# A change to a kernel

A Trainium2 kernel in Tile. Each change is traced through the code before it is run; then its result is given, and at the end why.

## The inputs

From the reference program:

~~~python
D_MODEL = 1024
BATCH = 1
SEQ = 1024
DEPTH = 1
CHUNK = 64
N_META = 16
Q_BLOCK = 128
D_MIX = D_MODEL
FOX_HEADS = 8
FOX_HEAD_DIM = 64
FOX_WIDTH = FOX_HEADS * FOX_HEAD_DIM
HG_HEADS = 4
HG_EXPAND = 128
HG_HEAD_V = (D_MIX - FOX_WIDTH) // HG_HEADS
HG_K = HG_HEADS * HG_EXPAND
HG_V = HG_HEADS * HG_HEAD_V
D_FF = -(-8 * D_MODEL // (3 * 256)) * 256
EPS = 1e-6
MASK_VALUE = -1e30
LOG_F_MIN = -30.0
IN_SIZES = (FOX_WIDTH, FOX_WIDTH, FOX_WIDTH, FOX_HEADS, HG_K, HG_K, HG_V, HG_V)
IN_COLS = sum(IN_SIZES)
kernel_name = "hymba_fox_hgrn2_hybrid_trunk"
_drawn_inputs = setup_inputs
def setup_inputs(seed: int = 0) -> dict:
    key = jax.random.key(seed)
    ks = jax.random.split(key, 14)
    nrm = lambda k, shape, s: jax.random.normal(k, shape, jnp.float32) * s
    return {
        "x": nrm(ks[0], (BATCH, SEQ, D_MODEL), 1.0),
        "meta": nrm(ks[1], (N_META, D_MODEL), 1.0),
        "norm_mix_w": 1.0 + nrm(ks[2], (DEPTH, D_MODEL), 0.02),
        "w_in": nrm(ks[3], (DEPTH, D_MODEL, IN_COLS), D_MODEL ** -0.5),
        "fox_f_bias": 2.0 + nrm(ks[4], (DEPTH, FOX_HEADS), 0.5),
        "hgrn_lb_raw": nrm(ks[5], (DEPTH, HG_K), 1.0),
        "hgrn_norm_w": 1.0 + nrm(ks[6], (DEPTH, HG_HEAD_V), 0.02),
        "w_out": nrm(ks[7], (DEPTH, D_MIX, D_MODEL), D_MIX ** -0.5),
        "norm_ffn_w": 1.0 + nrm(ks[8], (DEPTH, D_MODEL), 0.02),
        "w_ffn_gate": nrm(ks[9], (DEPTH, D_MODEL, D_FF), D_MODEL ** -0.5),
        "w_ffn_up": nrm(ks[10], (DEPTH, D_MODEL, D_FF), D_MODEL ** -0.5),
        "w_ffn_down": nrm(ks[11], (DEPTH, D_FF, D_MODEL), D_FF ** -0.5),
        "norm_final_w": 1.0 + nrm(ks[12], (D_MODEL,), 0.02),
    }
def setup_inputs(seed=0):
    import zlib
    import numpy as np
    out = dict(_drawn_inputs(seed))
    spreads = {}
    factors = {'meta': 3.198,
     'norm_mix_w': 3.728,
     'hgrn_norm_w': 6.38,
     'norm_ffn_w': 12.284,
     'norm_final_w': 8.34}
    for name, (base, spread) in spreads.items():
        noise = np.random.default_rng([zlib.crc32(name.encode()), seed]).standard_normal(out[name].shape)
        drawn = base * np.exp(spread * noise) if base else spread * noise
        out[name] = __import__('jax').numpy.asarray(drawn.astype(out[name].dtype))
    for name, factor in factors.items():
        out[name] = (out[name] * factor).astype(out[name].dtype)
    return out
~~~

## The kernel

This version passes the check below.

~~~python
from contextlib import ExitStack
import concourse.bass as bass
import concourse.tile as tile
from concourse import mybir
from concourse._compat import with_exitstack
from concourse.masks import make_identity
F32 = mybir.dt.float32
F32R = mybir.dt.float32r
I32 = mybir.dt.int32
AF = mybir.ActivationFunctionType
ALU = mybir.AluOpType
AX = mybir.AxisListType
PSUM = bass.MemoryType.PSUM
DRAM = bass.MemoryType.DRAM
P = 128
D = 1024
KT = D // P
META = 16
SEQ = 1024
L = META + SEQ
NT = SEQ // P
HEADS = 8
HD = 64
HGH = 4
DFF = 2816
FT = DFF // P
EPS = 1e-6
BIG = 1e30
ECLAMP = 2.0 ** 60
HF_MIN = -41.0
DIRECT = 0
ORDER = (0, 1, 4, 2, 5, 3, 6, 7)
XJ = 0
WO1 = (4, 5, 6, 7)
WO2 = (0, 1, 2, 3)
WTAGS = ("w_st", "w_st", "w_hi", "w_lo")
WARM = 12
LOG_F_MIN = -30.0
C_FQ, C_FK, C_FV, C_FF, C_HQ, C_HF, C_HI, C_HG = 0, 512, 1024, 1536, 1544, 2056, 2568, 3080
def f32(ap):
    return ap.bitcast(F32)
@with_exitstack
def hybrid_trunk(
    ctx: ExitStack,
    tc: tile.TileContext,
    x: bass.AP,
    meta: bass.AP,
    norm_mix_w: bass.AP,
    w_in: bass.AP,
    fox_f_bias: bass.AP,
    hgrn_lb_raw: bass.AP,
    hgrn_norm_w: bass.AP,
    w_out: bass.AP,
    norm_ffn_w: bass.AP,
    w_ffn_gate: bass.AP,
    w_ffn_up: bass.AP,
    w_ffn_down: bass.AP,
    norm_final_w: bass.AP,
    out: bass.AP,
):
    nc = tc.nc
    vec, act, pool, pe, sync = nc.vector, nc.scalar, nc.gpsimd, nc.tensor, nc.sync
    act.preload_act_table_set("natural_log_exp_and_others")
    dram = ctx.enter_context(tc.tile_pool(name="dram", bufs=1, space=DRAM))
    v_dram = dram.tile([NT + 1, P, HEADS, P], F32, name="v_dram")
    hv_dram = dram.tile([NT + 1, P, HGH * P], F32, name="hv_dram")
    nl_dram = dram.tile([HEADS, L], F32, name="nl_dram")
    mix_dram = dram.tile([KT, P, SEQ], F32, name="mix_dram")
    QN = ("A11", "A12", "A22", "S1", "S2", "S3", "S4")
    h_q = {n: [dram.tile([2, P, 512], F32, name=f"{n}_{d}") for d in range((FT // 2 + 1) // 2)] for n in QN}
    h_dram = dram.tile([NT, P, D], F32, name="h_dram")
    left = lambda name, bufs=1: tc.tile_pool(name=name, bufs=bufs, side="left")
    right = lambda name, bufs=1: tc.tile_pool(name=name, bufs=bufs, side="right")
    w2h_pool, norm_pool = right("w2h"), right("norm", 2)
    w2h, npool = w2h_pool.__enter__(), norm_pool.__enter__()
    xm = npool.tile([P, D], F32, name="xt", tag="xt", bufs=3)
    sync.dma_start(out=xm[:META], in_=meta)
    wb = npool.tile([P, D], F32, name="wb", bufs=1)
    sync.dma_start(out=wb, in_=norm_mix_w[0, :].partition_broadcast(P))
    const = ctx.enter_context(left("const"))
    ident = const.tile([P, P], F32, name="ident")
    make_identity(nc, ident)
    zero = const.tile([P, P], F32, name="zero")
    pool.memset(zero, 0.0)
    small = ctx.enter_context(left("small", 4))
    def rstd(ss, n, rows, width):
        v = small.tile([P, 8], F32, name="rs_v", tag="rs_v")[:rows, :width]
        y = small.tile([P, 8], F32, name="rs_y", tag="rs_y")[:rows, :width]
        t = small.tile([P, 8], F32, name="rs_t", tag="rs_t")[:rows, :width]
        vec.tensor_scalar(v, ss, 1.0 / n, EPS, ALU.mult, ALU.add)
        act.activation(y, v, AF.Ln)
        act.activation(y, y, AF.Exp, scale=-0.5)
        vec.tensor_mul(t, y, y)
        vec.tensor_mul(t, t, v)
        vec.tensor_scalar(t, t, -0.5, 1.5, ALU.mult, ALU.add)
        vec.tensor_mul(y, y, t)
        return y
    w1 = ctx.enter_context(left("w1", 2))
    uT_pool = left("uT")
    uT = uT_pool.__enter__()
    u = (uT.tile([P, KT, L], F32R, name="u_hi"), uT.tile([P, KT, L], F32R, name="u_lo"))
    psg = ctx.enter_context(tc.tile_pool(name="psg", bufs=2, space=PSUM))
    ps_pool = tc.tile_pool(name="ps", bufs=2, space=PSUM)
    ps = ps_pool.__enter__()
    def bank(tag, bufs=None):
        return (psg if tag in ("g", "o") else ps).tile([P, 512], F32, name=tag, tag=tag, **({"bufs": bufs} if bufs else {}))
    dense = lambda: bank("dense", 3)
    hold = []
    def later(ins):
        for h_ in hold:
            after(ins, h_)
        return ins
    def split(hi, lo, src, engine=None):
        later(act.copy(hi, src))
        return later((engine or vec).tensor_sub(lo, src, f32(hi)))
    def norm_transpose(u, xt, rows, wb, xn_pool, col):
        xn = xn_pool.tile([P, D], F32, name="xn", tag="xn")
        junk = xn
        ss = small.tile([P, 1], F32, name="ss", tag="ss")
        act.activation(junk[:rows], xt[:rows], AF.Square, accum_out=ss[:rows])
        r = rstd(ss[:rows], D, rows, 1)
        vec.scalar_tensor_tensor(xn[:rows], xt[:rows], r, wb[:rows], ALU.mult, ALU.mult)
        for g in range(2):
            pt = bank("tr")
            p3 = pt.rearrange("p (k t) -> p k t", t=P)
            for k in range(4):
                pe.transpose(p3[:, k, :rows], xn[:rows, (4 * g + k) * P:(4 * g + k + 1) * P], ident[:rows, :rows])
            hi = u[0][:, 4 * g:4 * g + 4, col:col + rows]
            act.copy(hi, p3[:, :, :rows])
            vec.tensor_sub(u[1][:, 4 * g:4 * g + 4, col:col + rows], p3[:, :, :rows], f32(hi))
    def load_m(c0, wsrc, engine=None):
        st = w1.tile([P, KT, P], F32, name="w_st", tag="w_st")
        sync.dma_start(out=st, in_=wsrc.rearrange("(k p) c -> p k c", p=P)[:, :, c0:c0 + P])
        hi = w1.tile([P, KT, P], F32R, name="w_hi", tag="w_hi")
        lo = w1.tile([P, KT, P], F32R, name="w_lo", tag="w_lo")
        split(hi, lo, st, engine)
        return hi, lo
    def after(ins, other):
        tc.add_manual_dep(ins.ins, other.ins.name,
                          mybir.DependencyInfo(mybir.DependencyClass.NoSync, mybir.DependencyReason.DATA), reason="order")
    def mm3(o, ah, al, bh, bl, first=True, last=True, skip=False):
        pe.matmul(o, lhsT=ah, rhs=bh, start=first, stop=False, skip_group_check=skip)
        pe.matmul(o, lhsT=ah, rhs=bl, start=False, stop=False, skip_group_check=skip)
        pe.matmul(o, lhsT=al, rhs=bh, start=False, stop=last, skip_group_check=skip)
    def form1(u, w, c0, n):
        o = dense()
        hi, lo = w
        for k in range(KT):
            mm3(o[:, :n], hi[:, k, :], lo[:, k, :], u[0][:, k, c0:c0 + n], u[1][:, k, c0:c0 + n], k == 0, k == KT - 1)
        return o[:, :n]
    FULL = ((0, 348), (348, 346), (694, 346))
    REAL = ((META, 512), (META + 512, 512))
    def load_w2(pool_, c0, n, name, tags=("w_st",) * 4, between=None):
        res = []
        for j in range(4):
            st = w1.tile([P, 2, n], F32, name="w_st", tag=tags[j])
            sync.dma_start(out=st, in_=w_in[0, j * 256:(j + 1) * 256, c0:c0 + n].rearrange("(k p) c -> p k c", p=P))
            hi = pool_.tile([P, 2, n], F32R, name=f"{name}h{j}", bufs=1)
            lo = pool_.tile([P, 2, n], F32R, name=f"{name}l{j}", bufs=1)
            if between:
                between(j)
            split(hi, lo, st)
            res.append((hi, lo))
        return res
    def form2(w, col, c0, n, rows=P):
        o = dense()
        for k in range(KT):
            wh, wl = w[k // 2]
            mm3(o[:rows, :n], u[0][:, k, col:col + rows], u[1][:, k, col:col + rows],
                wh[:, k % 2, c0:c0 + n], wl[:, k % 2, c0:c0 + n], k == 0, k == KT - 1)
        return o
    TILES = [(NT, META, 0)] + [(t, P, META + t * P) for t in range(NT)]
    with ExitStack() as norm_ctx:
        norm_ctx.callback(w2h_pool.__exit__, None, None, None)
        norm_ctx.callback(norm_pool.__exit__, None, None, None)
        whi = None
        def hi_tile(slot, rows, col):
            o = form2(whi, col, 0, 512, rows)
            hvt = npool.tile([P, HGH * P], F32, name="hvt", tag="hvt")
            act.copy(hvt[:rows], o[:rows])
            sync.dma_start(out=hv_dram[slot, :rows], in_=hvt[:rows])
        xts = {0: xm}
        def load_x(i):
            xts[i] = npool.tile([P, D], F32, name="xt", tag="xt", bufs=3)
            sync.dma_start(out=xts[i], in_=x[0, TILES[i][0] * P:(TILES[i][0] + 1) * P, :])
        for i, (slot, rows, col) in enumerate(TILES):
            if i == 0:
                wu = bank("o", 1)
                for _ in range(WARM):
                    pe.matmul(wu[:, :P], lhsT=zero, rhs=zero, start=True, stop=True)
                whi = load_w2(w2h, C_HI, 512, "whi", WTAGS, lambda j: load_x(1) if j == XJ else None)
            else:
                if i not in xts:
                    load_x(i)
            xt = xts[i]
            norm_transpose(u, xt, rows, wb, npool, col)
            if i:
                hi_tile(*TILES[i - 1])
        hi_tile(*TILES[-1])
    fbias = const.tile([P, HEADS], F32, name="fbias")
    sync.dma_start(out=fbias, in_=fox_f_bias[0, :].partition_broadcast(P))
    lbraw = const.tile([P, HGH], F32, name="lbraw")
    sync.dma_start(out=lbraw, in_=hgrn_lb_raw[0, :].rearrange("(h p) -> p h", p=P))
    hnw = const.tile([P, 1], F32, name="hnw")
    sync.dma_start(out=hnw, in_=hgrn_norm_w[0, :].rearrange("(p o) -> p o", o=1))
    lbe = const.tile([P, HGH], F32, name="lbe")
    vec.tensor_sub(lbe, lbraw, lbraw)
    act.activation(lbe, lbe, AF.Exp)
    lbs = const.tile([P, HGH], F32, name="lbs")
    vec.reciprocal(lbs, lbe)
    vec.tensor_mul(lbs, lbs, lbe)
    lb = const.tile([P, HGH], F32, name="lb")
    vec.tensor_sub(lb, lbs, lbs)
    omlb = const.tile([P, HGH], F32, name="omlb")
    vec.tensor_scalar(omlb, lb, -1.0, 1.0, ALU.mult, ALU.add)
    lnomlb = const.tile([P, HGH], F32, name="lnomlb")
    act.activation(lnomlb, omlb, AF.Ln)
    fv_pool = left("fv", 2)
    fv = fv_pool.__enter__()
    hg_pool = right("hg", 2)
    hg = hg_pool.__enter__()
    def keep(t, pattern, base, cm):
        pool.affine_select(out=t, in_=t, pattern=pattern, compare_op=ALU.is_ge, fill=0.0, base=base, channel_multiplier=cm)
    mbase = hg.tile([P, P], F32, name="mbase", bufs=1)
    pool.memset(mbase, 1.0)
    mb3 = mbase.rearrange("p (a b) -> p a b", b=4)
    keep(mb3, [[4, 32], [1, 4]], 0, -1)
    keep(mb3, [[-4, 32], [0, 4]], 0, 1)
    mlev = {}
    for lev in (4, 8, 16):
        m = hg.tile([P, 256], F32, name=f"mlev{lev}", bufs=1)
        pool.memset(m, 1.0)
        m4 = m.rearrange("p (c a b) -> p c a b", c=4, b=lev)
        keep(m4, [[0, 4], [-2 * lev, 64 // lev], [0, lev]], 0, 1)
        keep(m4, [[0, 4], [2 * lev, 64 // lev], [0, lev]], lev - 1, -1)
        mlev[lev] = m.bitcast(I32).rearrange("p (a b) -> p a b", b=lev)
    reset4 = hg.tile([P, 512], F32, name="reset4", bufs=1)
    pool.memset(reset4, 1.0)
    pool.memset(reset4.rearrange("p (a b) -> p a b", b=4)[:, :, 0:1], 0.0)
    def fox_v(wv, z, tiles):
        for slot, rows, col in tiles:
            oa = form2(wv, col, 0, 256, rows)
            ob = form2(wv, col, 256, 264, rows)
            vt = fv.tile([P, HEADS, P], F32R, name="vt", tag="vt")
            for g, o in ((0, oa), (1, ob)):
                src = o[:rows, 0:256].rearrange("p (h d) -> p h d", d=HD)
                act.copy(vt[:rows, 4 * g:4 * g + 4, 0:HD], src)
                vec.tensor_sub(vt[:rows, 4 * g:4 * g + 4, HD:P], src, f32(vt[:rows, 4 * g:4 * g + 4, 0:HD]))
            sync.dma_start(out=v_dram[slot, :rows], in_=f32(vt[:rows]))
            vec.tensor_add(z[:rows, slot, :], ob[:rows, 256:264], fbias[:rows])
    def fox_gates(z):
        az = fv.tile([P, NT + 1, HEADS], F32, name="az", bufs=1)
        act.activation(az, z, AF.Abs)
        act.activation(az, az, AF.Exp, scale=-1.0)
        act.activation(az, az, AF.Ln, bias=1.0)
        vec.tensor_scalar(z, z, 0.0, None, ALU.min)
        vec.tensor_sub(z, z, az)
        nlT = fv.tile([HEADS, L], F32, name="nlT", tag="vt")
        for (dst, slots) in ((0, (NT,)), (META, (0, 1, 2, 3)), (META + 512, (4, 5, 6, 7))):
            pt = bank("tr")
            rows = META if slots[0] == NT else P
            for j, s in enumerate(slots):
                pe.transpose(pt[:HEADS, j * P:j * P + rows], z[:rows, s, :], ident[:rows, :rows])
            act.copy(nlT[:, dst:dst + rows * len(slots)], pt[:HEADS, :rows * len(slots)])
        resetg = fv.tile([HEADS, L], F32, name="resetg", tag="vt")
        pool.memset(resetg, 1.0)
        for g in range(1, 4):
            pool.memset(resetg[:, META + 256 * g:META + 256 * g + 1], 0.0)
        vec.tensor_tensor_scan(nlT, resetg, nlT, 0.0, ALU.mult, ALU.add)
        sync.dma_start(out=nl_dram, in_=nlT)
    def hgrn_proj(h):
        g = hg.tile([P, L], F32, name="hg_g", tag="hg_g")
        nk = hg.tile([P, L], F32, name="hg_n", tag="hg_n")
        w = load_m(C_HF + h * P, w_in[0])
        for c0, n in FULL:
            o = form1(u, w, c0, n)
            xs = hg.tile([P, 512], F32, name="gx", tag="gx", bufs=1)[:, :n]
            e = hg.tile([P, 512], F32, name="ge", tag="ge")[:, :n]
            l = hg.tile([P, 512], F32, name="gs", tag="gs")[:, :n]
            gc = g[:, c0:c0 + n]
            vec.tensor_scalar(xs, o, HF_MIN, None, ALU.max)
            act.activation(e, xs, AF.Exp, scale=-1.0)
            act.activation(l, e, AF.Ln, bias=1.0)
            act.activation(gc, e, AF.Ln, bias=1.0, scale=lb[:, h:h + 1])
            vec.tensor_sub(gc, gc, l)
            vec.tensor_scalar(gc, gc, LOG_F_MIN, None, ALU.max)
            vec.scalar_tensor_tensor(nk[:, c0:c0 + n], xs, lnomlb[:, h:h + 1], l, ALU.subtract, ALU.add)
        qs, sgs = [], []
        for (c, sc, tag, lst) in ((C_HQ, float(P) ** -0.5, "hg_q", qs), (C_HG, 1.0, "hg_s", sgs)):
            w = load_m(c + h * P, w_in[0])
            for c0, n in REAL:
                o = form1(u, w, c0, n)
                e = hg.tile([P, 512], F32, name="ge", tag="ge")
                s = hg.tile([P, 512], F32, name="gs", tag="gs")
                act.activation(e, o, AF.Exp, scale=-1.0)
                pool.tensor_scalar(e, e, ECLAMP, 0.0, ALU.min, ALU.max)
                act.activation(s, e, AF.Ln, bias=1.0)
                act.activation(s, s, AF.Exp, scale=-1.0)
                q = hg.tile([P, 512], F32, name=tag, tag=tag)
                vec.scalar_tensor_tensor(q, o, sc, s, ALU.mult, ALU.mult)
                lst.append(q)
        return g, nk, qs, sgs
    def hgrn_compute(h, g, nk, qs, sgs):
        hv = hg.tile([P, NT + 1, P], F32, name="hv", tag="hv", bufs=1)
        sync.dma_start(out=hv[:, :NT, :], in_=hv_dram[:NT, :, h * P:(h + 1) * P].rearrange("t p c -> p t c"))
        sync.dma_start(out=hv[:META, NT, :], in_=hv_dram[NT, :META, h * P:(h + 1) * P])
        pm = hg.tile([P, META], F32, name="pm", tag="pm")
        vec.tensor_tensor_scan(pm, reset4[:, 1:2].to_broadcast([P, META]), g[:, :META], 0.0, ALU.mult, ALU.add)
        kdm = hg.tile([P, META], F32, name="kdm", tag="kdm")
        vec.tensor_add(kdm, pm, nk[:, :META])
        act.activation(kdm, kdm, AF.Exp, scale=-1.0, bias=pm[:, META - 1:META])
        pt = bank("tr")
        pe.transpose(pt[:META, :P], kdm, ident)
        kdmT = hg.tile([META, P], F32, name="kdmT", tag="kdmT", bufs=1)
        act.copy(kdmT, pt[:META, :P])
        pt = bank("tr")
        pe.matmul(pt[:, :P], lhsT=kdmT, rhs=hv[:META, NT, :], start=True, stop=True)
        S = hg.tile([P, P], F32, name="S", tag="S", bufs=3)
        act.copy(S, pt[:, :P])
        for un in range(2):
            col = META + 512 * un
            gu, nu, q = g[:, col:col + 512], nk[:, col:col + 512], qs[un]
            AT = hg.tile([P, 4, P], F32, name="AT", tag="AT")
            pool.memset(AT, 0.0)
            Pt = hg.tile([P, 512], F32, name="hP", tag="hP")
            vec.tensor_tensor_scan(Pt, reset4, gu, 0.0, ALU.mult, ALU.add)
            R = hg.tile([P, 512], F32, name="hR", tag="hR")
            E = hg.tile([P, 512], F32, name="hE", tag="hE")
            X = hg.tile([P, 512], F32, name="hX", tag="hX", bufs=3)
            Y = hg.tile([P, 512], F32, name="hY", tag="hY", bufs=1)
            P3 = Pt.rearrange("p (a b) -> p a b", b=4)
            E3 = E.rearrange("p (a b) -> p a b", b=4)
            R3 = R.rearrange("p (a b) -> p a b", b=4)
            vec.tensor_sub(E3, P3, P3[:, :, 1:2].to_broadcast([P, 128, 4]))
            vec.tensor_add(R, nu, E)
            act.activation(X, E, AF.Exp)
            act.activation(Y, R, AF.Exp, scale=-1.0)
            vec.tensor_sub(R3, R3, E3[:, :, 3:4].to_broadcast([P, 128, 4]))
            vec.tensor_mul(X, X, q)
            gb = bank("g")
            for c in range(4):
                pe.matmul(gb[:, c * P:(c + 1) * P], lhsT=Y[:, c * P:(c + 1) * P], rhs=X[:, c * P:(c + 1) * P], start=True, stop=True)
            vec.copy_predicated(AT, mbase.bitcast(I32).unsqueeze(1).to_broadcast([P, 4, P]), gb.rearrange("p (c t) -> p c t", t=P))
            def gram(lev, X, late):
                gb = bank("g")
                for c in range(4):
                    if lev >= 32:
                        m = pe.matmul(gb[:64, c * 64:(c + 1) * 64], lhsT=X[:, c * 64:(c + 1) * 64],
                                      rhs=X[:, 256 + c * 64:256 + (c + 1) * 64], start=True, stop=True)
                    else:
                        r = X[:, c * P:(c + 1) * P].rearrange("p (a s b) -> p a s b", s=2, b=lev)[:, :, 1, :]
                        m = pe.matmul(gb[:, c * 64:(c + 1) * 64], lhsT=X[:, c * P:(c + 1) * P], rhs=r, start=True, stop=True)
                    if c == 0:
                        after(m, late)
                g3 = gb[:, :256].rearrange("p (c t) -> p c t", t=64)
                if lev <= 16:
                    a = AT.rearrange("p c (a s b) -> p (c a) s b", s=2, b=lev)[:, :, 1, :]
                    vec.copy_predicated(a, mlev[lev], gb[:, :256].rearrange("p (a b) -> p a b", b=lev))
                elif lev == 32:
                    act.copy(AT[0:32, :, 32:64], g3[0:32, :, 0:32])
                    act.copy(AT[64:96, :, 96:128], g3[32:64, :, 32:64])
                else:
                    act.copy(AT[0:64, :, 64:128], g3[0:64, :, :])
            pending = None
            for lev in (4, 8, 16, 32, 64):
                nb = 256 // lev
                P4 = Pt.rearrange("p (a s b) -> p a s b", s=2, b=lev)
                R4 = R.rearrange("p (a s b) -> p a s b", s=2, b=lev)
                q4 = q.rearrange("p (a s b) -> p a s b", s=2, b=lev)
                X = hg.tile([P, 512], F32, name="hX", tag="hX", bufs=3)
                X4 = X.rearrange("p (s a b) -> p a s b" if lev >= 32 else "p (a s b) -> p a s b", s=2, b=lev)
                act.activation(X4[:, :, 0, :], R4[:, :, 0, :], AF.Exp, scale=-1.0)
                act.activation(X4[:, :, 1, :], P4[:, :, 1, :], AF.Exp)
                vec.tensor_sub(R4[:, :, 0, :], R4[:, :, 0, :], P4[:, :, 1, lev - 1:lev].to_broadcast([P, nb, lev]))
                vec.tensor_add(P4[:, :, 1, :], P4[:, :, 1, :], P4[:, :, 0, lev - 1:lev].to_broadcast([P, nb, lev]))
                late = vec.tensor_mul(X4[:, :, 1, :], X4[:, :, 1, :], q4[:, :, 1, :])
                if pending is not None:
                    gram(*pending, late)
                pending = (lev, X)
            kd = hg.tile([P, 512], F32, name="hX", tag="hX", bufs=3)
            act.activation(kd, R, AF.Exp, scale=-1.0)
            act.activation(Pt, Pt, AF.Exp)
            qd = hg.tile([P, 512], F32, name="hY", tag="hY", bufs=1)
            late = vec.tensor_mul(qd, Pt, q)
            gram(*pending, late)
            pt = bank("tr")
            for c in range(4):
                pe.transpose(pt[:, c * P:(c + 1) * P], kd[:, c * P:(c + 1) * P], ident)
            kdT = hg.tile([P, 512], F32, name="hE", tag="hE")
            act.copy(kdT, pt)
            sb = bank("tr")
            for c in range(4):
                pe.matmul(sb[:, c * P:(c + 1) * P], lhsT=kdT[:, c * P:(c + 1) * P], rhs=hv[:, 4 * un + c, :], start=True, stop=True)
            ob = bank("o", 1)
            for c in range(4):
                oc = ob[:, c * P:(c + 1) * P]
                pe.matmul(oc, lhsT=AT[:, c, :], rhs=hv[:, 4 * un + c, :], start=True, stop=False)
                pe.matmul(oc, lhsT=qd[:, c * P:(c + 1) * P], rhs=S, start=False, stop=True)
                Sn = hg.tile([P, P], F32, name="S", tag="S", bufs=3)
                vec.scalar_tensor_tensor(Sn, S, Pt[:, c * P + P - 1:c * P + P], sb[:, c * P:(c + 1) * P], ALU.mult, ALU.add)
                S = Sn
            y = hg.tile([P, 512], F32, name="hE", tag="hE")
            ss = small.tile([P, 4], F32, name="oss", tag="oss")
            for c in range(4):
                act.activation(y[:, c * P:(c + 1) * P], ob[:, c * P:(c + 1) * P], AF.Square, accum_out=ss[:, c:c + 1])
            r = rstd(ss, P, P, 4)
            for c in range(4):
                act.activation(y[:, c * P:(c + 1) * P], ob[:, c * P:(c + 1) * P], AF.Copy, scale=r[:, c:c + 1])
            pt = bank("tr")
            for c in range(4):
                pe.transpose(pt[:, c * P:(c + 1) * P], y[:, c * P:(c + 1) * P], ident)
            zt = hg.tile([P, 512], F32, name="hX", tag="hX", bufs=3)
            vec.scalar_tensor_tensor(zt, pt, hnw[:, 0:1], sgs[un], ALU.mult, ALU.mult)
            sync.dma_start(out=mix_dram[4 + h, :, 512 * un:512 * un + 512], in_=zt)
    def fox_proj(p, fxk):
        KS = [fxk.tile([P, L], F32R, name=f"KS{j}", tag=f"KS{j}") for j in range(2)]
        QA = [fxk.tile([P, SEQ], F32R, name=f"QA{j}", tag=f"QA{j}") for j in range(2)]
        wk, wq = (load_m(c + p * P, w_in[0], pool if p else None) for c in (C_FK, C_FQ))
        lanes = [(0, slice(0, 64), slice(64, 128)), (1, slice(64, 128), slice(0, 64))]
        def keys(i):
            c0, n = FULL[i]
            o = form1(u, wk, c0, n)
            for j, a, b in lanes:
                act.copy(KS[j][a, c0:c0 + n], o[a])
                vec.tensor_sub(KS[j][b, c0:c0 + n], o[a], f32(KS[j][a, c0:c0 + n]))
        def queries(i):
            c0, n = REAL[i]
            o = form1(u, wq, c0, n)
            q = slice(c0 - META, c0 - META + n)
            for j, a, b in lanes:
                act.activation(QA[j][a, q], o[a], AF.Copy, scale=-0.125)
                vec.scalar_tensor_tensor(QA[j][b, q], o[a], -0.125, f32(QA[j][a, q]), ALU.mult, ALU.subtract)
        keys(0)
        queries(0)
        rest = ((lambda: keys(1)), (lambda: (keys(2), queries(1))))
        return KS, QA, rest
    def fox_head_load(p, j):
        h = 2 * p + j
        vt = fx.tile([P, NT + 1, P], F32R, name=f"v{j}", tag=f"v{j}", bufs=1)
        sync.dma_start(out=f32(vt[:, :NT, :]), in_=v_dram[:NT, :, h, :].rearrange("t p c -> p t c"))
        pool.memset(f32(vt[0:48, NT, :]), 0.0)
        for r0 in (0, 32):
            sync.dma_start(out=f32(vt[r0:r0 + META, NT, :]), in_=v_dram[NT, :META, h, :])
        nl = fx.tile([P, L], F32, name=f"nl{j}", tag=f"nl{j}", bufs=1)
        sync.dma_start(out=nl, in_=nl_dram[h, :].partition_broadcast(P))
        tg = fx.tile([P, 4], F32, name=f"tg{j}", tag=f"tg{j}", bufs=2)
        vec.tensor_scalar(tg[:, 0:4], nl[:, META + 255::256], -1.0, None, ALU.mult)
        return vt, nl, tg
    CHUNKS = {144: (256,), 272: (272,), 400: (400,), 528: (264, 264), 656: (328, 328), 784: (392, 392), 912: (456, 456), 1040: (348, 346, 346)}
    def fox_group(p, j, g, KS, QA, vt, nl, tg, mixp):
        QB = fx.tile([P, 256], F32R, name="QB", tag="QB")
        qc = 256 * g
        sync.dma_start(out=f32(QB[0:64]), in_=f32(QA[64:128, qc:qc + 256]))
        sync.dma_start(out=f32(QB[64:128]), in_=f32(QA[0:64, qc:qc + 256]))
        rs = small.tile([P, 2], F32, name="rs", tag="rs")
        Ss = []
        for ii in range(2):
            i = 2 * g + ii
            n = META + P * (i + 1)
            dm = fx.tile([P, P], F32, name="dm", tag="dm")
            pool.affine_select(out=dm, in_=nl[:, n - P:n], pattern=[[-1, P]], compare_op=ALU.is_ge, fill=BIG, base=0, channel_multiplier=1)
            S = fx.tile([P, L], F32, name="S_", tag="S_", bufs=4)
            mx = small.tile([P, 4], F32, name="mx", tag="mx")
            c0, prev, m = 0, 3e38, 0
            for w in CHUNKS[n]:
                sc = bank("g")
                pe.matmul(sc[:, :w], lhsT=QA[:, P * i:P * (i + 1)], rhs=KS[:, c0:c0 + w], start=True, stop=False)
                pe.matmul(sc[:, :w], lhsT=QB[:, P * ii:P * (ii + 1)], rhs=KS[:, c0:c0 + w], start=False, stop=True)
                e = min(c0 + w, n - P)
                for a, b, bias in ((c0, e, nl[:, c0:e]), (n - P, n, dm)):
                    if b > c0 + w:
                        continue
                    vec.tensor_tensor_reduce(out=S[:, a:b], in0=sc[:, a - c0:b - c0], in1=bias, scale=1.0, scalar=prev,
                                             op0=ALU.add, op1=ALU.min, accum_out=mx[:, m:m + 1])
                    prev = mx[:, m:m + 1]
                    m += 1
                c0 += w
            act.activation(S[:, :n], S[:, :n], AF.Exp, scale=-1.0, bias=prev, accum_out=rs[:, ii:ii + 1])
            Ss.append(S)
        rr = small.tile([P, 2], F32, name="rr", tag="rr")
        vec.reciprocal(rr, rs)
        ob = bank("o", 1)
        def pv_meta():
            pt = bank("tr")
            for ii in range(2):
                pe.transpose(pt[:META, ii * P:(ii + 1) * P], Ss[ii][:, 0:META], ident)
            m = mzs[(j + g) % 2]
            act.copy(m[0:META], pt[:META, :256])
            return ((NT, m, 48),), vec.tensor_sub(m[32:48], pt[:META, :256], f32(m[0:META]))
        def pv_pair(b):
            pt = bank("tr")
            blks = ((256, 2 * b), (0, 2 * b + 1))
            for o, blk in blks:
                for ii in range(2):
                    if blk <= 2 * g + ii:
                        c = META + blk * P
                        pe.transpose(pt[:, o + ii * P:o + (ii + 1) * P], Ss[ii][:, c:c + P], ident)
            if b < g:
                hi = fx.tile([P, 512], F32R, name="PH", tag="PH", bufs=3)
                lo = fx.tile([P, 512], F32R, name="PL", tag="PL", bufs=3)
                s0 = 0
            else:
                hi, lo = dzs[(j + g) % 2]
                s0 = P
            act.copy(hi[:, s0:], pt[:, s0:])
            last = vec.tensor_sub(lo[:, s0:], pt[:, s0:], f32(hi[:, s0:]))
            return [(blk, t[:, o:o + 256], P) for o, blk in blks for t in (hi, lo)], last
        def pv_mm(parts, _, late):
            for i, (blk, r, rows) in enumerate(parts):
                m = pe.matmul(ob[:, :256], lhsT=vt[:rows, blk, :], rhs=r, start=blk == NT, stop=blk == 2 * g + 1 and i == 3)
                if i == 0 and late is not None:
                    after(m, late)
        pend = pv_meta()
        for b in range(g + 1):
            nxt = pv_pair(b)
            pv_mm(*pend, nxt[-1])
            pend = nxt
        pv_mm(*pend, None)
        rb = bank("tr")
        for ii in range(2):
            pe.transpose(rb[:HD, ii * P:(ii + 1) * P], rr[:, ii:ii + 1].to_broadcast([P, HD]), ident)
        t = fx.tile([HD, 256], F32, name="ot", tag="ot", bufs=1)
        act.copy(t, ob[HD:P, :256])
        vec.tensor_add(t, t, ob[0:HD, :256])
        vec.tensor_mul(mixp[j * HD:(j + 1) * HD], t, rb[:HD, :256])
        if g < 3:
            w = META + 256 * (g + 1)
            pool.tensor_scalar(nl[:, :w], nl[:, :w], 1.0, tg[:, g:g + 1], ALU.mult, ALU.add)
    def fox_compute(p, KS, QA, rest, extra=None):
        heads = [fox_head_load(p, j) for j in range(2)]
        for g in range(4):
            mixp = fx.tile([P, 256], F32, name="mixp", tag="mixp")
            for j in range(2):
                fox_group(p, j, g, KS[j], QA[j], *heads[j], mixp)
            sync.dma_start(out=mix_dram[p, :, 256 * g:256 * (g + 1)], in_=mixp)
            if g < 2:
                rest[g]()
            if extra:
                extra(g)
    a = hgrn_proj(0)
    wv = load_w2(fv, C_FV, 520, "wv")
    z = fv.tile([P, NT + 1, HEADS], F32, name="z", bufs=1)
    vec.memset(z[:, NT, :], 0.0)
    for s in range(3):
        hgrn_compute(s, *a)
        a = hgrn_proj(s + 1)
        fox_v(wv, z, TILES[3 * s:3 * s + 3])
    fox_gates(z)
    fv_pool.__exit__(None, None, None)
    fxk0_pool = left("fxk0")
    fxk0 = fxk0_pool.__enter__()
    hgrn_compute(3, *a)
    b = fox_proj(0, fxk0)
    hg_pool.__exit__(None, None, None)
    fx_pool, fxk1_pool = right("fx", 2), right("fxk1")
    fx, fxk1 = fx_pool.__enter__(), fxk1_pool.__enter__()
    mzs = [fx.tile([48, 256], F32R, name=f"mz{i}", bufs=1) for i in range(2)]
    dzs = [[fx.tile([P, 512], F32R, name=f"dz{n_}{i}", bufs=1) for n_ in "hl"] for i in range(2)]
    for t in mzs:
        pool.memset(f32(t), 0.0)
    for t in dzs[0] + dzs[1]:
        pool.memset(f32(t[:, 0:P]), 0.0)
    for s in range(3):
        if s:
            b = fox_proj(s, (fxk0, fxk1)[s % 2])
        fox_compute(s, *b)
    fxk0_pool.__exit__(None, None, None)
    b = fox_proj(3, fxk1)
    op_pool, wo_pool = left("op", 2), left("wo")
    wos, op, wo = {}, None, None
    def load_wo(ks):
        for k in ks:
            st = w1.tile([P, D], F32, name="w_st", tag="w_st")
            sync.dma_start(out=st, in_=w_out[0, k * P:(k + 1) * P, :])
            hi = wo.tile([P, D], F32R, name=f"woh{k}")
            lo = wo.tile([P, D], F32R, name=f"wol{k}")
            split(hi, lo, st)
            wos[k] = (hi, lo)
    def after_group(g):
        nonlocal op, wo
        if g == 1:
            uT_pool.__exit__(None, None, None)
            op, wo = op_pool.__enter__(), wo_pool.__enter__()
        load_wo(((), WO1, WO2, ())[g])
    fox_compute(3, *b, after_group)
    fxk1_pool.__exit__(None, None, None)
    fx_pool.__exit__(None, None, None)
    blocks = {}
    def block(pool_, name):
        blocks[name] = (pool_.tile([P, 4, 512], F32R, name=f"{name}_hi"), pool_.tile([P, 4, 512], F32R, name=f"{name}_lo"))
    def put(name, t, src):
        c = slice(t * P, (t + 1) * P)
        return split(blocks[name][0][:, :, c], blocks[name][1][:, :, c], src)
    u2a_pool = right("u2a")
    u2a = u2a_pool.__enter__()
    for name in ("B11", "B21", "B22", "T2", "T3"):
        block(u2a, name)
    wb2 = op.tile([P, D], F32, name="wb2", bufs=1)
    sync.dma_start(out=wb2, in_=norm_ffn_w[0, :].partition_broadcast(P))
    def out_proj(t):
        ts_ = slice(t * P, (t + 1) * P)
        mt = op.tile([P, KT, P], F32, name="mt", tag="mt", bufs=1)
        mh = op.tile([P, KT, P], F32R, name="mh", tag="mh", bufs=1)
        ml = op.tile([P, KT, P], F32R, name="ml", tag="ml", bufs=1)
        for a, b in ((4, 8), (0, 3), (3, 4)):
            sync.dma_start(out=mt[:, a:b, :], in_=mix_dram[a:b, :, ts_].rearrange("k p c -> p k c"))
            split(mh[:, a:b, :], ml[:, a:b, :], mt[:, a:b, :])
        ht = op.tile([P, D], F32, name="ht", tag="ht")
        sync.dma_start(out=ht, in_=x[0, ts_, :])
        os_ = (dense(), dense())
        order = (4, 5, 6, 7, 0, 1, 2, 3)
        for ks in (order[:7], order[7:]):
            for half in range(2):
                hs = slice(512 * half, 512 * half + 512)
                for k in ks:
                    mm3(os_[half], mh[:, k, :], ml[:, k, :], wos[k][0][:, hs], wos[k][1][:, hs], k == 4, k == 3)
        for half in range(2):
            hs = slice(512 * half, 512 * half + 512)
            vec.tensor_add(ht[:, hs], ht[:, hs], os_[half])
        sync.dma_start(out=h_dram[t], in_=ht)
        return ht
    def norm2(t, ht=None):
        return norm2_rest(norm2_first(t, ht))
    def norm2_first(t, ht=None, keep_psum=False):
        if ht is None:
            ht = op.tile([P, D], F32, name="h2", tag="h2")
            sync.dma_start(out=ht, in_=h_dram[t])
        s = op.tile([P, KT, P], F32, name="sT", tag="ml" if t == 7 else "sT", bufs=1)
        junk = s.rearrange("p k c -> p (k c)")
        ss = small.tile([P, 2], F32, name="ss2", tag="ss2")
        for half in range(2):
            hs = slice(512 * half, 512 * half + 512)
            act.activation(junk[:, hs], ht[:, hs], AF.Square, accum_out=ss[:, half:half + 1])
        vec.tensor_add(ss[:, 0:1], ss[:, 0:1], ss[:, 1:2])
        r = rstd(ss[:, 0:1], D, P, 1)
        xn = op.tile([P, D], F32, name="xn", tag="h2")
        for hs in (slice(0, 512), slice(512, 1024)):
            last = vec.scalar_tensor_tensor(xn[:, hs], ht[:, hs], r, wb2[:, hs], ALU.mult, ALU.mult)
        return xn, s, keep_psum, last
    def norm2_rest(first):
        xn, s, keep_psum, _ = first
        pts = []
        for g in range(2):
            pt = bank("tr")
            for k in range(4):
                pe.transpose(pt[:, k * P:(k + 1) * P], xn[:, (4 * g + k) * P:(4 * g + k + 1) * P], ident)
            pts.append(pt.rearrange("p (k t) -> p k t", t=P))
            if not keep_psum:
                act.copy(s[:, 4 * g:4 * g + 4, :], pts[-1])
        return (s, pts) if keep_psum else s
    def pair(t, s1, ta, pts=None):
        c = slice(t * P, (t + 1) * P)
        b11, b21 = ([f32(b[:, :, c]) for b in blocks[n]] for n in ("B11", "B21"))
        b12, b22 = s1[:, :4, :], s1[:, 4:, :]
        t1, t2 = ta[:, :4, :], ta[:, 4:, :]
        sub = pool.tensor_sub if pts is None else vec.tensor_sub
        p12, p22 = (b12, b22) if pts is None else pts
        sub(t1, p12, b11[0])
        sub(t1, t1, b11[1])
        if pts is not None:
            act.copy(b22, p22)
        sub(t2, p22, t1)
        put("T2", t, t2)
        sub(b12, b22, p12)
        done = put("T3", t, b12)
        put("B22", t, b22)
        sub(t2, t2, b21[0])
        sub(t2, t2, b21[1])
        return done
    def ffn_src(wsrc, m):
        return wsrc[0].rearrange("(k p) c -> p k c", p=P)[:, :, m * P:(m + 1) * P]
    def ffn_raw(m):
        sts = []
        for wsrc in (w_ffn_gate, w_ffn_up):
            st = w1.tile([P, KT, P], F32, name="w_st", tag="w_st")
            sync.dma_start(out=st, in_=ffn_src(wsrc, m))
            sts.append(st)
        return sts
    def gate_parts(hi, lo):
        return [[(hi[:, k, :], lo[:, k, :]) for k in range(j, j + 4)] for j in (0, 4)]
    def ffn_load(m):
        sts = ffn_raw(m)
        hi, lo = [w1.tile([P, KT, P], F32R, name=n_, tag=n_) for n_ in ("w_hi", "w_lo")]
        split(hi, lo, sts[0])
        return gate_parts(hi, lo), sts
    def ffn_sums(sts):
        A11, A12, A21, A22 = (t[:, j:j + 4, :].rearrange("p k c -> p (k c)") for t in sts for j in (0, 4))
        S1, S2, S3, S4 = (fw.tile([P, 512], F32, name="sS", tag="sS", bufs=4) for _ in range(4))
        vec.tensor_add(S1, A21, A22)
        vec.tensor_sub(S2, S1, A11)
        vec.tensor_sub(S3, A11, A21)
        vec.tensor_sub(S4, A12, S2)
        parts = [[fw.tile([P, 512], F32R, name=n_, tag=n_, bufs=5) for n_ in ("bh", "bl")] for _ in range(5)]
        return parts, (S2, S3, S1, S4, A22)
    def ffn_splits(sums, which):
        for i in which:
            split(*sums[0][i], sums[1][i])
    def ffn_parts(gate, sums):
        return gate + [[(h_[:, k * P:(k + 1) * P], l_[:, k * P:(k + 1) * P]) for k in range(4)] for h_, l_ in sums[0]]
    def ffn_prep(m):
        gate, sts = ffn_load(m)
        sums = ffn_sums(sts)
        ffn_splits(sums, range(5))
        return ffn_parts(gate, sums)
    def product(o, a, name, cont=False):
        bh, bl = blocks[name]
        for k in range(4):
            mm3(o, a[k][0], a[k][1], bh[:, k, :], bl[:, k, :], not cont and k == 0, k == 3, cont)
    def first_product(a):
        c11 = bank("g")
        product(c11, a, "B11")
        p1 = fw.tile([P, 512], F32, name="p1", tag="p1", bufs=2)
        act.copy(p1, c11)
        return c11, p1
    tas = [None] * 4
    hts = {ORDER[0]: out_proj(ORDER[0])}
    for i, t in enumerate(ORDER):
        if i < NT - 1:
            hts[ORDER[i + 1]] = out_proj(ORDER[i + 1])
        else:
            wo_pool.__exit__(None, None, None)
        if t < 4:
            s_ = norm2(t, hts[t] if i >= DIRECT else None)
            put("B11", t, s_[:, :4, :])
            put("B21", t, s_[:, 4:, :])
            continue
        p_, tag = ((w1, "w_hi"), (w1, "w_lo"), (op, "mt"), (op, "mh"))[t - 4]
        tas[t - 4] = p_.tile([P, KT, P], F32, name=f"ta{t}", tag=tag, **({"bufs": 1} if p_ is op else {}))
        if t < 6:
            s_, pts_, = norm2_rest(norm2_first(t, hts[t], True))
            pair(t - 4, s_, tas[t - 4], pts_)
    s6 = norm2(6, hts[6])
    u2b_pool, fw_pool = right("u2b"), right("fw", 2)
    u2b, fw = u2b_pool.__enter__(), fw_pool.__enter__()
    for name in ("T1", "T4"):
        block(u2b, name)
    loaded = ffn_load(0)
    n7 = norm2_first(7, hts[7], True)
    spare = [op.tile([P, KT, P], F32R, name=n_, tag=n_) for n_ in ("h2", "ht")]
    raw1 = ffn_raw(1)
    split(*spare, raw1[0])
    gates = [loaded[0], gate_parts(*spare)]
    sums = [ffn_sums(loaded[1])]
    ffn_splits(sums[0], (4,))
    firsts = [first_product(g_[0]) for g_ in gates]
    product(firsts[0][0], gates[0][1], "B21", True)
    hold.append(n7[-1])
    s7, p7s = norm2_rest(n7)
    product(firsts[1][0], gates[1][1], "B21", True)
    pair(2, s6, tas[2])
    t3 = pair(3, s7, tas[3], p7s)
    ffn_splits(sums[0], range(4))
    sums.append(ffn_sums(raw1))
    ffn_splits(sums[1], range(5))
    hold.append(t3)
    for j, name in ((0, "T1"), (4, "T4")):
        for t in range(4):
            put(name, t, tas[t][:, j:j + 4, :])
    hold.clear()
    op_pool.__exit__(None, None, None)
    ps_pool.__exit__(None, None, None)
    ps2 = ctx.enter_context(tc.tile_pool(name="ps2", bufs=5, space=PSUM))
    fw2 = ctx.enter_context(left("fw2", 2))
    def bank2():
        return ps2.tile([P, 512], F32, name="pb", tag="pb")
    def tmp(tag):
        return fw2.tile([P, 512], F32, name=tag, tag=tag)
    def gate_up(ms, preps, c11=None, p1=None):
        n = range(len(ms))
        A11, A12, S2, S3, S1, S4, A22 = zip(*preps)
        u3, c22, g0 = ([tmp(t) for i in n] for t in ("u3", "c22", "g0"))
        if c11 is None:
            c11, p1 = zip(*(first_product(a) for a in A11))
        for i in n:
            p6 = bank2()
            product(p6, S2[i], "T2")
            vec.tensor_add(p1[i], p1[i], p6)
            if len(ms) == 1:
                product(c11[0], A12[0], "B21", True)
        for i in n:
            p7 = bank2()
            product(p7, S3[i], "T3")
            vec.tensor_add(u3[i], p1[i], p7)
        c12 = [bank2() for i in n]
        for i in n:
            product(c12[i], S1[i], "T1")
            vec.tensor_add(c22[i], u3[i], c12[i])
        for i in n:
            p4 = bank2()
            product(p4, A22[i], "T4")
            vec.tensor_sub(u3[i], u3[i], p4)
        for i in n:
            product(c12[i], S4[i], "B22", True)
            vec.tensor_add(p1[i], p1[i], c12[i])
            act.activation(g0[i], c11[i], AF.Silu)
            vec.tensor_mul(g0[i], g0[i], u3[i])
            act.activation(p1[i], p1[i], AF.Silu)
            vec.tensor_mul(p1[i], p1[i], c22[i])
            h_sums(ms[i], g0[i], p1[i], u3[i], c22[i])
    even = []
    def h_store(name, i, t):
        sync.dma_start(out=h_q[name][i // 2][i % 2], in_=t)
    def h_sums(m, h0, h1, s1, s2):
        i = m // 2
        if m % 2 == 0:
            even[:] = (h0, h1, s2)
            vec.tensor_sub(s1, h0, h1)
            h_store("A11", i, h0)
            h_store("S3", i, s1)
            return
        g0_, p1_, s4 = even
        vec.tensor_add(s1, p1_, h1)
        vec.tensor_sub(s2, s1, g0_)
        vec.tensor_sub(s4, h0, s2)
        for name, t in (("A12", h0), ("A22", h1), ("S1", s1), ("S2", s2), ("S4", s4)):
            h_store(name, i, t)
    gate_up((0, 1), [ffn_parts(*a) for a in zip(gates, sums)], *zip(*firsts))
    for m in range(2, FT):
        gate_up((m,), (ffn_prep(m),))
    tc.keep_in_program_order(act.preload_act_table_set("natural_log_exp_and_others"))
    ND = (FT // 2 + 1) // 2
    DN = [2] * (ND - 1) + [FT // 2 - 2 * (ND - 1)]
    w_q = w_ffn_down[0].rearrange("(i r p) c -> r p i c", r=2, p=P)
    slots = {}
    def w_load(t, n, d):
        r, c = int(n[1]) - 1, int(n[2]) - 1
        sync.dma_start(out=t, in_=w_q[r, :, 2 * d:2 * d + DN[d], 512 * c:512 * c + 512])
    def where(d, pool_):
        return (dk, "x") if d in (2, ND - 1) else (pool_, "")
    def stage_a(n, d):
        c = DN[d]
        st = fw2.tile([P, c, 512], F32, name="h_st", tag="h_st")
        sync.dma_start(out=st, in_=h_q[n][d][:c].rearrange("i p c -> p i c"))
        pool_, x_ = where(d, fw2)
        hi = pool_.tile([P, c, 512], F32R, name="h_hi", tag="h_hi" + x_)
        lo = pool_.tile([P, c, 512], F32R, name="h_lo", tag="h_lo" + x_)
        split(hi, lo, st)
        return hi, lo
    def stage_b(n, d):
        c = DN[d]
        st = slots.get((n, d))
        if st is None:
            st = w1.tile([P, c, 512], F32, name="w_st", tag="w_st")
            w_load(st, n, d)
        pool_, x_ = where(d, w1)
        hi = pool_.tile([P, c, 512], F32R, name="w_hi", tag="w_hi" + x_)
        lo = pool_.tile([P, c, 512], F32R, name="w_lo", tag="w_lo" + x_)
        split(hi, lo, st)
        return hi, lo
    pa = [bank2(), bank2(), bank2(), bank("g")]
    pb = [bank2(), bank2(), bank("g"), bank("o", 1)]
    PROD = [("A11", "B11", pa), ("A12", "B21", pb), ("S4", "B22", pa), ("S1", "T1", pb),
            ("S2", "T2", pa), ("S3", "T3", pb), ("A22", "T4", pa)]
    items = [(p, d) for p in range(7) for d in range(ND)]
    staged = {}
    def stage(j):
        if j < len(items):
            p, d = items[j]
            staged[j] = (stage_a(PROD[p][0], d), stage_b(PROD[p][1], d))
    def mults(j, ts=range(4)):
        p, d = items[j]
        (ah, al), (bh, bl) = staged[j]
        o = PROD[p][2]
        for k in range(DN[d]):
            for t in ts:
                c = slice(t * P, (t + 1) * P)
                mm3(o[t], ah[:, k, c], al[:, k, c], bh[:, k, :], bl[:, k, :],
                    d == 0 and k == 0, d == ND - 1 and k == DN[d] - 1)
    AHEAD = 2
    for j in range(AHEAD):
        stage(j)
    for p_ in (fw_pool, u2b_pool, u2a_pool):
        p_.__exit__(None, None, None)
    dk = ctx.enter_context(right("dk"))
    def slot(n, d, tag):
        slots[n, d] = dk.tile([P, DN[d], 512], F32, name=f"{n}_{d}", tag=f"{tag}_{d}")
        return slots[n, d]
    def fetch(n, d):
        w_load(slot(n, d, n), n, d)
    def t1(d):
        vec.tensor_sub(slot("T1", d, "T1"), slots["B12", d], slots["B11", d])
    def t2(d):
        slots["T2", d] = slots["B11", d]
        vec.tensor_sub(slots["T2", d], slots["B22", d], slots["T1", d])
    def t3(d):
        slots["T3", d] = slots["B12", d]
        vec.tensor_sub(slots["T3", d], slots["B22", d], slots["B12", d])
    def t4(d):
        slots["T4", d] = slots["B21", d]
        vec.tensor_sub(slots["T4", d], slots["T2", d], slots["B21", d])
    us = [fw2.tile([P, 512], F32, name=f"u_{t}", tag=("u3", "c22")[t % 2]) for t in range(4)]
    rs = [None] * 8
    def rows(t, tag):
        rs[t] = dk.tile([P, D], F32, name=f"r{t}", tag=tag)
        sync.dma_start(out=rs[t], in_=h_dram[t])
    n0, n1 = slice(0, 512), slice(512, 1024)
    def add(o, x, op_=None):
        (op_ or vec.tensor_add)(o, o, x)
    def evac(p, t):
        a, b, r0, r1, u_ = pa[t], pb[t], rs[t], rs[t + 4], us[t]
        if p == 0:
            act.copy(u_, a)
            add(r0[:, n0], a)
        elif p == 1:
            add(r0[:, n0], b)
        elif p == 2:
            add(r0[:, n1], a)
        elif p == 3:
            add(r0[:, n1], b)
            add(r1[:, n1], b)
        elif p == 4:
            add(u_, a)
            add(r0[:, n1], u_)
        elif p == 5:
            add(u_, b)
            add(r1[:, n1], u_)
            add(r1[:, n0], u_)
        else:
            add(r1[:, n0], a, vec.tensor_sub)
    parts = {}
    def final_half(t, n):
        y, ss = parts.get(t) or (dk.tile([P, D], F32, name="y", tag=f"B1{1 + t // 4}_{t % 4}"), small.tile([P, 2], F32, name="ss3", tag="ss3", bufs=8))
        parts[t] = (y, ss)
        i = 0 if n is n0 else 1
        junk = fw2.tile([P, 512], F32, name="junk", tag="g0")
        act.activation(junk, rs[t][:, n], AF.Square, accum_out=ss[:, i:i + 1])
        vec.tensor_mul(y[:, n], rs[t][:, n], wb3[:, n])
    def final(t):
        y, ss = parts[t]
        vec.tensor_add(ss[:, 0:1], ss[:, 0:1], ss[:, 1:2])
        r = rstd(ss[:, 0:1], D, P, 1)
        act.mul(y[:, n0], y[:, n0], r)
        sync.dma_start(out=out[0, t * P:(t + 1) * P, n0], in_=y[:, n0])
        vec.tensor_scalar(y[:, n1], y[:, n1], r, None, ALU.mult)
        sync.dma_start(out=out[0, t * P:(t + 1) * P, n1], in_=y[:, n1])
    work = {}
    def at(j, f, *args):
        work.setdefault(j, []).append((f, args))
    def each(j, f):
        for t in range(4):
            at(j + t, f, t)
    for d in range(ND):
        at(max(d - 2, 0) if d > 1 else 8 + d, fetch, "B11", d)
        at(2 + d, fetch, "B21", d)
        at(8 + d, fetch, "B22", d)
        at(10 + d, fetch, "B12", d)
        at(15 + d, t1, d)
        at(18 + d, t2, d)
        at(24 + d, t3, d)
        at(30 + d, t4, d)
    for p in range(6):
        each(ND * (p + 1), lambda t, p=p: evac(p, t))
    each(3, lambda t: rows(t, f"r{t}"))
    each(22, lambda t: rows(t + 4, f"T1_{t}"))
    each(31, lambda t: final_half(t, n0))
    each(31, lambda t: final_half(t, n1))
    each(32, final)
    each(37, lambda t: final_half(t + 4, n1))
    for j in range(len(items)):
        p, d = items[j]
        stage(j + AHEAD)
        for f, args in work.get(j, ()):
            f(*args)
        if j == 29:
            wb3 = dk.tile([P, D], F32, name="wb3", tag="B11_4")
            sync.dma_start(out=wb3, in_=norm_final_w.partition_broadcast(P))
        if p == 6 and d >= ND - 2:
            if d == ND - 2:
                for t in range(4):
                    for jj in (j, j + 1):
                        if jj not in staged:
                            stage(jj)
                        mults(jj, (t,))
                    evac(6, t)
                    final_half(t + 4, n0)
                    final(t + 4)
            continue
        mults(j)
_INS = ["x", "meta", "norm_mix_w", "w_in", "fox_f_bias", "hgrn_lb_raw", "hgrn_norm_w", "w_out",
        "norm_ffn_w", "w_ffn_gate", "w_ffn_up", "w_ffn_down", "norm_final_w"]
def kernel(**inputs):
    import numpy as _np
    import concourse.bacc as _bacc
    import concourse.tile as _tile
    from concourse.bass_utils import run_bass_kernel_spmd as _run
    nc = _bacc.Bacc("TRN2", target_bir_lowering=False, num_devices=1)
    arrays, args = {}, []
    for name in _INS:
        a = _np.ascontiguousarray(inputs[name])
        arrays[f"in_{name}_dram"] = a
        args.append(nc.dram_tensor(f"in_{name}_dram", a.shape, mybir.dt.from_np(a.dtype), kind="ExternalInput").ap())
    args.append(nc.dram_tensor("out_0_dram", (1, SEQ, D), F32, kind="ExternalOutput").ap())
    with _tile.TileContext(nc) as tc:
        hybrid_trunk(tc, *args)
    r = _run(nc, [arrays], core_ids=[0])
    return r.results[0]["out_0_dram"]
~~~

## The check

Each version is built for the chip and then run in the instruction-level simulator with its race detector on. The run must end, and the outputs must be finite and agree with the reference within bounds. A version can fail by a data race, a semaphore race, a deadlock, NaN or inf, wrong values, a read of memory that it has not written, or a refusal by the build. The simulator fills memory that was never written with NaN and refuses most reads of bytes that still belong to an earlier tile. Tile gives a tile its slot at its first write; tiles of one tag take their slots in the order in which the code first writes them, while other ready work may be reordered; a deadlock over slots is found when the kernel is built.

## Change 1, to the kernel above

~~~diff
--- before.py
+++ after.py
@@ -955,21 +955,21 @@
     each(31, lambda t: final_half(t, n0))
     each(31, lambda t: final_half(t, n1))
     each(32, final)
-    each(37, lambda t: final_half(t + 4, n1))
+    each(36, lambda t: final_half(t + 4, n1))
     for j in range(len(items)):
         p, d = items[j]
-        stage(j + AHEAD)
+        if j + AHEAD not in staged:
+            stage(j + AHEAD)
         for f, args in work.get(j, ()):
             f(*args)
         if j == 29:
             wb3 = dk.tile([P, D], F32, name="wb3", tag="B11_4")
             sync.dma_start(out=wb3, in_=norm_final_w.partition_broadcast(P))
-        if p == 6 and d >= ND - 2:
-            if d == ND - 2:
+        if p == 6 and d >= ND - 3:
+            if d == ND - 3:
+                stage(j + 2)
                 for t in range(4):
-                    for jj in (j, j + 1):
-                        if jj not in staged:
-                            stage(jj)
+                    for jj in range(j, j + 3):
                         mults(jj, (t,))
                     evac(6, t)
                     final_half(t + 4, n0)
~~~

### Trace

1. The diff, in order.
 - `each(37, ...)` becomes `each(36, lambda t: final_half(t + 4, n1))`. It touches `rs[4..7]` columns 512:1024, y tiles in dk tags `B12_0..B12_3`, `ss3`, junk in tag `g0`, and `wb3`.
 - `stage(j + AHEAD)` gains the guard `if j + AHEAD not in staged`.
 - The tail starts at `d >= ND - 3` instead of `ND - 2`, adds `stage(j + 2)`, and covers `range(j, j + 3)`. It touches the staged hi/lo tiles of the last three items and the four `pa` banks.

2. Constants. FT = 22, so ND = (11 + 1)//2 = 6 and DN = [2,2,2,2,2,1]. There are 42 items, and p == 6 covers j = 36..41 with d = 0..5. `d == ND - 3` is d = 3, so j = 39. The old tail entered at j = 40 with items 40 and 41; the new one enters at 39 with items 39, 40 and 41.

3. Is each item multiplied exactly once for each t? For j = 36, 37, 38 (d = 0, 1, 2), `mults(j)` runs in full. At j = 39 the tail runs jj = 39, 40, 41 for each t, then `continue` skips `mults(39)`. At j = 40 and 41, d is 4 and 5, the inner `if` is false, and `continue` skips again. Start is at d == 0, k == 0 (j = 36); stop is at d == 5, k == 0, because DN[5] - 1 = 0. Each `pa[t]` group therefore gets start, middle and stop once, in the same k order as before.

4. PSUM banks. `pa` holds three `bank2` tiles and one `g`; `pb` holds two `bank2`, one `g` and the `o` bank: 5 + 2 + 1 = 8 distinct banks. The t-first order keeps one open group per bank, so one group's start cannot clear another's written bits. `evac(6, t)` reads `pa[t]` after `mults(41, (t,))`, and the following matmuls go to `pa[t+1]`, another bank.

5. The guard. For j = 0 the key 2 is absent, because only 0 and 1 were pre-staged, so `stage(2)` runs. For j = 20 key 22 is absent and it stages. At j = 39 key 41 is absent, so `stage(41)` runs. For j = 40 and 41, keys 42 and 43 are absent, yet `stage` returns because `j < len(items)` is false. The guard never suppresses anything.

6. The tail's `stage(j + 2)` is again `stage(41)`, unguarded. Item 41 is therefore staged twice, and `staged[41]` is overwritten by the second copy. Does this exhaust a slot? `where(5, ...)` gives `(dk, "x")`, and dk has one buffer: `h_hix`, `h_lox`, `w_hix`, `w_lox`. Their previous tiles belong to item 38 (d = 2), whose readers `mults(38)` were issued at j = 38. The first copy of 41 waits for those matmuls. Its own accessors are only the two instructions of `split`, which precede the second copy and depend on nothing later. The second copy then takes the slot. No matmul refers to the first copy, so no reader is left holding an old slot and no cycle forms.

7. The other inputs of the duplicate. `stage_a` takes another `h_st` (two buffers), whose occupants are released once their splits finish. It reloads `h_q["A22"][5][:1]`, DRAM stored by `h_sums` in the FFN loop. `stage_b` finds `slots["T4", 5]`, produced by `t4(5)` at j = 35, so no `w_st` is allocated. That tile carries tag `B21_5`, which nothing claims afterwards. Both splits only read it, so the values are identical.

8. Can three items be live together? Item 39 (d = 3) and item 40 (d = 4) use `h_hi`/`h_lo` in fw2 and `w_hi`/`w_lo` in w1, both with two buffers. Item 41 is in the dk `x` tags. That is two plus one, which fits. Their previous occupants are items 36 and 37, multiplied in full at j = 36 and 37. Item 40 was staged at j = 38 and requires only item 37's release. Nothing after item 41 asks for a slot, so holding 39 and 40 until t = 3 blocks nobody.

9. Does `final_half(t + 4, n1)` at 36 + t read finished columns? `evac(5, t)` is also registered at 36 + t, and the `for p in range(6)` loop registers it before this `each`. `work[36]` thus runs `evac(5, 0)` with `add(r1[:, n1], u_)` first, then the half. The last trip is t = 3 at j = 39: `evac(5, 3)`, then `final_half(7, n1)`. `evac(6, t)` writes only `r1[:, n0]`. So n1 is final when squared and multiplied.

10. Was the shift needed, and is it enough? `final(t + 4)` now runs in j = 39's tail. It reads both `ss` columns and both halves of y. The n1 parts are emitted at j = 36..39, and work for j = 39 runs before the tail. With 37 the last would have come at j = 40; with 36 all four exist. The n0 parts are emitted in the tail just before `final`.

11. y slots. Tags `B12_0..3` held B12, which became T3. T3's last reader is the staging of items 30..33, emitted at j = 28..31, well before 36. `ss3` has eight buffers for eight tiles. Junk in `g0` has two buffers, each read by nobody after its own activation.

12. Does the earlier half tighten the `wb3` chain? `wb3` claims `B11_4` at j = 29, while `t4(4)` at j = 34 still reads the B11_4 bytes as T2. The wb3 load must wait for that read. `t4(4)` needs T2_4 and B21_4 and neither wb3 nor any y, so it can run ahead of the waiting halves. The moved halves sit at 36 and later, behind `t4(5)` at 35, and give `t4` no new predecessor.

13. Engine legality. The additions are the same DMA, ACT copy and VectorE subtract forms. PE emits the same matmuls in another order; the Trainium skill's TensorE page says matmuls start and complete in program order, so each bank's sum arrives in sequence. The pool tags and maximum shapes are unchanged, so space does not grow.

14. Weighing. The riskiest new access is the duplicate staging of item 41 into single-buffer `x` tags. It closes because the first copy is touched only by its own `split`, while `staged[41]` names the second copy before any `mults(41, ...)`. The second risk, reading unfinished n1 columns, closes through the registration order of `evac(5, t)`. The forecast is a correct run with one redundant staging.

Verdict before the run: it passes the check (chance of passing: 92 in 100).

### Result

The version passed the check.

## Why change 1 passed

A near version read memory that it had not written, or went out of bounds:

~~~text
RuntimeError: Attempt to read data for sbuf tensor ss3_12706 (id: 1887) accessed memory that's uninitialized
~~~

From that version to this one:

~~~diff
--- before.py
+++ after.py
@@ -956,5 +956,5 @@
     each(31, lambda t: final_half(t, n1))
     each(32, final)
-    each(37, lambda t: final_half(t + 4, n1))
+    each(36, lambda t: final_half(t + 4, n1))
     for j in range(len(items)):
         p, d = items[j]
~~~

The tail now starts at `d == ND - 3`, which is j = 39 with ND = 6. There it calls `final(t + 4)` for t = 0..3. `final` adds `ss[:, 0:1]` and `ss[:, 1:2]`, so both halves must have been emitted before it. The n0 half comes just before it in the tail. The n1 half comes only from `each(36, lambda t: final_half(t + 4, n1))`, which places t = 0..3 at j = 36, 37, 38, 39. At j = 39 the `work` loop runs before the tail, so tile 7 has its second sum.

The near version kept `each(37, ...)`, which gives j = 37..40. Tile 7's n1 half would be emitted at j = 40, after `final(7)` had been emitted at j = 39. Column 1 of its `ss3` tile was then unwritten, which fits the message about uninitialized `ss3_12706`. The message names neither reader nor column, so the `tensor_add` in `final(7)` is the likely one.

Moving the half earlier is safe because `evac(5, t)` is also at 36 + t and is registered first. It makes the last write to `r1[:, n1]`; `evac(6, t)` changes only `r1[:, n0]`. The deciding rule comes from the code and the check: a tile must be written before the instruction emitted to read it.

The trace in hindsight. The forecast was right. Step 10 decided it: the n1 halves fall at 36..39, and with 37 the last would fall at 40. Step 9 closed the other side through `evac(5, t)`. Step 14 ranks the redundant staging of item 41 as riskiest, while the near run shows that the placement of the n1 half was the edit that failure turned on.

Step 8 says "Nothing after item 41 asks for a slot". In fact the second staging of 41 takes slots, as do `junk` in tag `g0` and the `rstd` tiles. None of these needs the `h_hi`, `h_lo`, `w_hi` or `w_lo` slots of items 39 and 40, so its conclusion stands.

The pass settles for the check that the double staging and the `wb3` chain of step 12 cause no deadlock. Behaviour on the chip is not run.

To carry over. When a tail that consumes per-tile partial results is moved to an earlier trip, list the trip of every scheduled producer, the last tile's included, and check that each is emitted before its consumer and after the final update of its own input.
